# A change to a kernel

A Trainium2 kernel in raw Bass for eight cores. Each change is traced through the code before it is run; then its result is given, and at the end why.

## The inputs

From the reference program:

~~~python
D_MODEL = 1024
BATCH = 8
SEQ = 2048
DEPTH = 2
D_MIX = D_MODEL
DN_HEADS = 4
DN_DK = 128
DN_DV = 128
DN_CONV = 4
DN_CHUNK = 64
DN_WIDTH = DN_HEADS * DN_DV
DN_KEY_WIDTH = DN_HEADS * DN_DK
GLA_HEADS = 4
GLA_DK = 64
GLA_DV = 128
GLA_GATE_RANK = 16
GLA_TAU = 16.0
GLA_CHUNK = 16
GLA_WIDTH = GLA_HEADS * GLA_DV
GLA_KEY_WIDTH = GLA_HEADS * GLA_DK
IN_SIZES = (DN_KEY_WIDTH, DN_KEY_WIDTH, DN_WIDTH,
            DN_WIDTH,
            DN_HEADS, DN_HEADS,
            GLA_KEY_WIDTH, GLA_KEY_WIDTH, GLA_WIDTH,
            GLA_WIDTH,
            GLA_GATE_RANK)
D_IN_PROJ = 3 * 512 + 512 + 4 + 4 + 256 + 256 + 512 + 512 + 16
DEEPNORM_ALPHA = (2.0 * DEPTH) ** 0.25
DEEPNORM_BETA = (8.0 * DEPTH) ** -0.25
NORM_EPS = 1e-6
def setup_inputs(seed: int = 0) -> dict:
    key = jax.random.key(seed)
    ks = jax.random.split(key, 12)
    f32 = jnp.float32
    x = jax.random.normal(ks[0], (BATCH, SEQ, D_MODEL), f32)
    col_scale = jnp.concatenate([
        jnp.ones((2 * DN_KEY_WIDTH,), f32),
        jnp.full((DN_WIDTH,), DEEPNORM_BETA, f32),
        jnp.ones((DN_WIDTH + 2 * DN_HEADS + 2 * GLA_KEY_WIDTH,), f32),
        jnp.full((GLA_WIDTH,), DEEPNORM_BETA, f32),
        jnp.ones((GLA_WIDTH + GLA_GATE_RANK,), f32)])
    w_in = jax.random.normal(ks[1], (DEPTH, D_MODEL, D_IN_PROJ), f32) * (D_MODEL ** -0.5) * col_scale
    conv_w = jax.random.normal(ks[2], (DEPTH, DN_CONV, DN_KEY_WIDTH * 2 + DN_WIDTH), f32) * (DN_CONV ** -0.5)
    dn_a_log = jnp.log(jax.random.uniform(ks[3], (DEPTH, DN_HEADS), f32, 1.0, 16.0))
    dt = jnp.exp(jax.random.uniform(ks[4], (DEPTH, DN_HEADS), f32, math.log(1e-3), math.log(1e-1)))
    dn_dt_bias = dt + jnp.log(-jnp.expm1(-dt))
    gla_gate_w2 = jax.random.normal(ks[5], (DEPTH, GLA_GATE_RANK, GLA_KEY_WIDTH), f32) * (GLA_GATE_RANK ** -0.5)
    gla_gate_b = 0.1 * jax.random.normal(ks[6], (DEPTH, GLA_KEY_WIDTH), f32)
    dn_norm_g = 1.0 + 0.02 * jax.random.normal(ks[7], (DEPTH, DN_DV), f32)
    gla_norm_g = 1.0 + 0.02 * jax.random.normal(ks[8], (DEPTH, GLA_DV), f32)
    w_out = jax.random.normal(ks[9], (DEPTH, D_MIX, D_MODEL), f32) * (D_MIX ** -0.5) * DEEPNORM_BETA
    ln_g = 1.0 + 0.02 * jax.random.normal(ks[10], (DEPTH, D_MODEL), f32)
    ln_b = 0.02 * jax.random.normal(ks[11], (DEPTH, D_MODEL), f32)
    return {"x": x, "w_in": w_in, "conv_w": conv_w, "dn_a_log": dn_a_log,
            "dn_dt_bias": dn_dt_bias, "gla_gate_w2": gla_gate_w2, "gla_gate_b": gla_gate_b,
            "dn_norm_g": dn_norm_g, "gla_norm_g": gla_norm_g, "w_out": w_out,
            "ln_g": ln_g, "ln_b": ln_b}
~~~

## The kernel

This version passes the check below. Parts that the changes do not touch are left out, as marked.

~~~python
import contextlib
import numpy as np
import concourse.bass as bass
import concourse.mybir as mybir
from concourse.bass_utils import run_bass_kernel_spmd
F32 = mybir.dt.float32
F32R = mybir.dt.float32r
BF16 = mybir.dt.bfloat16
ALU = mybir.AluOpType
AF = mybir.ActivationFunctionType
T = 2048
D = 1024
KC = 8
DEPTH = 2
NCH = 16
NU = DEPTH * NCH
D_IN = 3608
ALPHA = (2.0 * DEPTH) ** 0.25
EPS = 1e-6
NEG = -30000.0
# ... lines 21 to 23 left out
SEMS = (
    "consts_ready", "params_in", "w8_in", "w2_in", "w8_ready", "nA_exp", "nA_ready", "dtb_ready", "gb_ready", "gain_ready",
    "ln_in", "xa_in0", "xa_in1", "xa_in2", "xa_in3", "xr_in0", "xr_in1", "stored0", "stored1",
    "a0_filled", "a0_read", "a1_filled", "a1_read",
    "halo_set", "halo_kept", "dgw_ready",
# ... lines 29 to 41 stand in the diff
def a_order(it):
    even = it % 2 == 0
    a1 = -2 <= it <= NU - 3
    a2 = 0 <= it < NU
    out = 1 <= it <= NU
    names = []
    def use(name, when):
        if when:
            names.append(name)
# ... lines 51 to 56 stand in the diff
    use("CV0", a1)
    use("PJ2", a1)
    use("CV1", a1)
# ... lines 60 to 73 left out
def build(layers):
    nc = bass.Bass("TRN2", target_bir_lowering=False)
    def din(name, shape):
# ... lines 77 to 83 stand in the diff
    gb_d = din("gate_b_t", [128, DEPTH, 2])
    gain_d = din("norm_g_t", [128, 2, DEPTH])
    w_out_d = din("w_out", [DEPTH, D, D])
# ... lines 87 to 90 left out
    with contextlib.ExitStack() as st:
        def sb(name, shape, dt=F32):
            return st.enter_context(nc.sbuf_tensor(name, list(shape), dt))
        S = {name: st.enter_context(nc.semaphore(name)) for name in SEMS}
        w_in = [st.enter_context(nc.semaphore("w_in%d" % i)) for i in range(NSLOT)]
        w = sb("w", [128, NSLOT, KC, 512], BF16)
        w8 = sb("w8", [128, DEPTH, KC, 24], BF16)
# ... lines 98 to 107 left out
        qhz = sb("qhz", [128, 2, 4, 256], BF16)
        kh = sb("kh", [128, 2, 2, 256], BF16)
        gA = sb("gA", [128, 512])
        gB = sb("gB", [128, 512])
        grT = sb("grT", [16, 256], BF16)
        sqs = sb("sqs", [128, 2, 4, 128], BF16)
        ET = sb("ET", [128, 4, 128])
        V = [sb("V%d" % i, [128, 4, 192]) for i in range(2)]
        BO = sb("BO", [128, 4, 64])
        T1s = sb("T1s", [64, 4, 64])
        Ms = sb("Ms", [64, 4, 64])
        TT = sb("TT", [128, 2, 4, 128], BF16)
        kG = sb("kG", [128, 4, 128], BF16)
        kdec = sb("kdec", [128, 2, 4, 128], BF16)
        vp = sb("vp", [128, 2, 4, 128], BF16)
        attn = sb("attn", [128, 2, 4, 128], BF16)
        wT = sb("wT", [128, 2, 4, 128], BF16)
# ... lines 125 to 130 left out
        oT = sb("oT", [128, 8, 128], BF16)
# ... lines 132 to 140 left out
        ident = sb("ident", [128, 128])
        ident_bf = sb("ident_bf", [128, 128], BF16)
        idc = sb("idc", [128, 64])
        maskLE = sb("maskLE", [128, 128])
        ones_f = sb("ones_f", [128, 1])
        ones_bf = sb("ones_bf", [128, 1], BF16)
        negU = sb("negU", [128, 128], BF16)
        zero3 = sb("zero3", [128, 2, 3])
        keep = sb("keep", [128, 512], BF16)
        convw = sb("convw", [128, DEPTH, 12, 4])
        alog = sb("alog", [128, DEPTH, 4])
        nA = sb("nA", [128, DEPTH, 4])
        dtb = sb("dtb", [128, DEPTH, 4])
        dtb16 = sb("dtb16", [128, DEPTH, 16])
        ngb = sb("ngb", [128, DEPTH, 2])
        gain = sb("gain", [128, 2, DEPTH])
# ... lines 157 to 163 left out
        neglbr = sb("neglbr", [128, 4])
        ein = sb("ein", [128, 12])
        cc = sb("cc", [128, 4])
        E = sb("E", [128, 3, 16])
        sq16 = sb("sq16", [128, 3, 4])
        ssq = sb("ssq", [128, 8])
        vv = sb("vv", [128, 8])
# ... lines 171 to 178 stand in the diff
        I = [ps("I0"), ps("I1")]
        P = ps("P")
        TB = ps("TB")
        RA = ps("RA")
        RO = ps("RO")
        def h4(ap):
            return ap.rearrange("p (h c) -> p h c", h=4)
        def h2(ap):
            return ap.rearrange("p (h c) -> p h c", h=2)
        def lev_bank(hf):
            return I[hf][:, 0:384].rearrange("p (h c) -> p h c", h=2)
        def col4(ap, width=128):
            return ap.unsqueeze(2).broadcast_to([128, 4, width])
# ... lines 192 to 195 left out
        def a_bank(name, it):
            return A[A_USE[name, it] % 2]
        def a_filled(name, it):
            k = A_USE[name, it]
            return S["a%d_filled" % (k % 2)], k // 2 + 1
# ... lines 201 to 203 left out
        def a_sem(name, it, what):
            return S["a%d_%s" % (A_USE[name, it] % 2, what)]
        def w_slab(l, s):
            return w[:, (NSLAB * l + s) % NSLOT]
        def w_loaded(l, s):
            i = NSLAB * l + s
            return w_in[i % NSLOT], 16 * (i // NSLOT + 1)
        def sp_prog(e):
            def params(out, in_):
                e.dma_start(out=out, in_=in_).then_inc(S["params_in"], 16)
            params(alog[:], alog_d.rearrange("l h -> (l h)").partition_broadcast(128))
# ... lines 215 to 222 stand in the diff
                    c = n % NCH
                    src = x_d if layer(n) == 0 else x1_d
# ... lines 225 to 243 left out
        def pool_prog(e):
            def tt(out, in0, in1, op):
                return e.tensor_tensor(out=out, in0=in0, in1=in1, op=op)
            def load_x(n):
                if not 0 <= n < NU:
                    return
                src = x_d if layer(n) == 0 else x1_d
                c = n % NCH
                if n >= 4:
                    e.wait_ge(*a_filled("XT", n - 8))
                if layer(n):
                    e.wait_ge(S["stored%d" % (c % 2)], 16 * (c // 2 + 1))
                e.dma_start(out=xa[:, n % 4, :], in_=src[c * 128:(c + 1) * 128, :]).then_inc(S["xa_in%d" % (n % 4)], 16)
            def load_w(l, s):
                if s < WO0_:
                    src = w_in_d[l].rearrange("(k p) c -> p k c", p=128)[:, :, SLAB_COLS[s]:SLAB_COLS[s] + 512]
                else:
                    src = w_out_d[l].rearrange("(k p) c -> p k c", p=128)[:, :, (s - WO0_) * 512:(s - WO0_ + 1) * 512]
                e.dma_start(out=w_slab(l, s), in_=src).then_inc(w_in[(NSLAB * l + s) % NSLOT], 16)
            def select(out, in_, base, cm, stp, cmp, fill, n=128):
                return e.affine_select(out=out, in_=in_, pattern=[[stp, n]], base=base, channel_multiplier=cm,
                                       compare_op=cmp, fill=fill)
# ... lines 266 to 280 stand in the diff
            e.memset(mhalf[:], -0.5)
# ... lines 282 to 315 stand in the diff
            def conv_of(u):
                b, i = divmod(u, 6)
                return ("CV%d" % (i % 4), 2 * b - 2 + i // 4)
            def halo_in(it, k):
                u = unit(it, k)
                b, i = divmod(u, 6)
                if u >= 2:
                    e.wait_ge(*a_filled(*conv_of(u - 2)))
# ... lines 324 to 338 left out
            def halo_out(it, k):
                u = unit(it, k)
                e.wait_ge(*a_read("PJ%d" % k, it))
                e.wait_ge(S["halo_set"], u + 1)
                e.tensor_copy(out=halo[:, u % 6], in_=raw[:, u % 2, :, 257:260]).then_inc(S["halo_kept"], 1)
            for it in range(FIRST, LAST + 1):
                n, r, m = it, it - 1, it + 1
                has_p, has_r, has_m = 0 <= n < NU, 0 <= r < NU, 0 <= m < NU
                a1 = -2 <= it <= NU - 3
# ... lines 348 to 353 stand in the diff
                if it == -2:
                    load_w(0, ZG_)
                    load_w(0, WO0_)
# ... lines 357 to 435 left out
                    e.tensor_copy(out=elast[:, b % 3], in_=src).then_inc(S["elast_ready"], 1)
                if 0 <= it + 2 < NU:
# ... lines 438 to 441 left out
                    kc = kT[:, (q // 2) % 2, :, chunk_sl(q)]
# ... lines 443 to 445 left out
                if has_r:
                    e.wait_ge(S["mv_ready"], r + 1)
                    e.tensor_scalar(out=ve, in0=mv[:, 1:2], scalar1=EPS, scalar2=None, op0=ALU.add).then_inc(S["ve_ready"], 1)
                    e.wait_ge(S["ve_ready"], r + 1)
                    tt(rstd, ve, mhalf[:, 0:1], ALU.pow).then_inc(S["rstd_ready"], 1)
        def pe_prog(e):
            def mm(out, lhsT, rhs, start=True, stop=True):
                return e.matmul(out, lhsT=lhsT, rhs=rhs, start=start, stop=stop)
            def a_free(name, it):
# ... lines 455 to 461 stand in the diff
                    s, c0 = (K_, Q_)[k // 2], (k % 2) * 256
                    if k == 0:
# ... lines 464 to 479 stand in the diff
                name = "CV%d" % k
                e.wait_ge(S["dgw_ready"], u + 1)
                e.wait_ge(S["halo_set"], u + 1)
                e.wait_ge(*a_read("PJ%d" % k, it))
                a_free(name, it)
                bank = a_bank(name, it)
# ... lines 486 to 489 left out
                ins.then_inc(a_sem(name, it, "filled"), 1)
            def token_major(name, it, s):
# ... lines 492 to 495 left out
                bank = a_bank(name, it)
# ... lines 497 to 499 left out
                ins.then_inc(a_sem(name, it, "filled"), 1)
            def out_proj(it, half, k0, k1):
                r = it - 1
                l = layer(r)
# ... lines 504 to 513 stand in the diff
                    ins.then_inc(a_sem(name, it, "filled"), 1)
            def level(n, lev):
# ... lines 516 to 522 stand in the diff
                        e.wait_ge(S["x0_ready"], n + 1)
                    elif lev > 2:
                        e.wait_ge(S["x_ready"], 10 * n + 2 * (lev - 3) + hf + 1)
                    out = lev_bank(hf)
                    for i in range(2):
                        h = 2 * hf + i
                        for lo in (0, 64):
                            p = slice(lo, lo + 64)
                            c0, c1 = (64, 128) if lev == 1 else (128, 192) if lev >= 5 else (64, 192)
                            ins = mm(out[p, i, c0:c1], src[p, h, 0:64], src[p, h, c0:c1])
                        if lev <= 5:
                            for lo in (0, 64):
# ... lines 535 to 552 stand in the diff
                                 start=False, stop=(h == 3))
                    ins.then_inc(S["et_filled"], 1)
# ... lines 555 to 566 stand in the diff
                        ins = mm(RA[:, c], wT[:, r % 2, h, :], S_bf[:, h, :], start=False, stop=True)
                    ins.then_inc(S["z_filled"], 1)
                if has_m:
                    b = m // 2
                    if it == -1:
                        e.wait_ge(S["w8_ready"], 1)
                    e.wait_ge(*a_read("XT", m - 4))
                    a_free("SM", it)
                    bank = a_bank("SM", it)
# ... lines 576 to 583 left out
                if has_p:
                    e.wait_ge(*a_read("CV3", 2 * (n // 2) - 2))
                    if n:
                        e.wait_ge(S["tt_ready"], n)
# ... lines 588 to 590 left out
                    for h in range(4):
# ... lines 592 to 601 stand in the diff
                    for h in range(4):
# ... lines 603 to 609 stand in the diff
                        if has_p:
                            e.wait_ge(S["et_ready"], n + 1)
                        for h in range(4):
                            ins = mm(P[:, h * 128:(h + 1) * 128], kdec[:, r % 2, h, :], zb[:, h, :])
                        ins.then_inc(S["S_filled"], 1)
# ... lines 615 to 634 stand in the diff
                    bank = a_bank("CUM", it)
                    mm(bank[:, 0:4], maskLE[:], g4[:])
                    mm(bank[:, 4:8], ones_f[:].broadcast_to([128, 128]), g4[:]).then_inc(a_sem("CUM", it, "filled"), 1)
                if a1:
                    pj(it, 1)
                if has_r:
                    e.wait_ge(S["ot_ready"], r + 1)
# ... lines 642 to 649 stand in the diff
                    for pr in range(2):
# ... lines 651 to 657 stand in the diff
                    e.wait_ge(S["ktok_ready"], r + 1)
# ... lines 659 to 687 left out
                if has_r:
# ... lines 689 to 691 left out
                    tb = TB[:].bitcast(BF16)
# ... lines 693 to 707 left out
                if has_p:
                    e.wait_ge(S["x_ready"], 10 * n + 10)
# ... lines 710 to 713 left out
                    ins.then_inc(S["mt_filled"], 1)
                if has_r:
                    out_proj(it, 1, 4, KC)
# ... lines 717 to 723 stand in the diff
                        ins = mm(bank[0:16, 0:256], w8[:, b // 8, kc, 8:24], xT[:, b % 3, kc, :],
                                 start=(kc == 0), stop=(kc == KC - 1))
                    ins.then_inc(a_sem("GR", it, "filled"), 1)
                if has_p:
                    e.wait_ge(S["mt_ready"], n + 1)
                    for h in range(4):
                        ins = mm(I[0][0:64, 256 + h * 64:256 + (h + 1) * 64], T1s[:, h, :], Ms[:, h, :])
                    ins.then_inc(S["x12_filled"], 1)
                if it <= NU - 5:
# ... lines 733 to 735 left out
                    bank = a_bank("XT", it)[:].bitcast(BF16)
# ... lines 737 to 739 left out
                if a1 and even:
                    b = it // 2 + 1
                    if it == -2:
                        e.wait_ge(S["w2_in"], 16 * DEPTH)
                    e.wait_ge(*a_read("GR", it))
                    a_free("GT", it)
                    bank = a_bank("GT", it)
                    for pr in range(2):
                        ins = mm(bank[:, pr * 256:(pr + 1) * 256], w2[:, b // 8, pr * 128:(pr + 1) * 128], grT[:])
                    ins.then_inc(a_sem("GT", it, "filled"), 1)
# ... lines 750 to 760 stand in the diff
                return e.activation(out=out, in_=in_, func=func, **kw)
            def evac(name, it, out, in_, func, **kw):
                e.wait_ge(*a_filled(name, it))
                return act(out, in_, func, **kw).then_inc(a_sem(name, it, "read"), 1)
# ... lines 765 to 773 left out
            def lu(n, lev):
                for hf in range(2):
# ... lines 776 to 799 stand in the diff
                        e.wait_ge(S["gb_ready"], 1)
                    else:
                        e.wait_ge(S["elast_ready"], b)
                    bank = a_bank("GT", it - 1)
                    for pr in range(2):
# ... lines 805 to 810 stand in the diff
                if has_m:
                    e.wait_ge(*a_read("SM", it))
                    act(e8[:], sm16[:, 0:8], AF.Exp).then_inc(S["e8_ready"], 1)
                    e.wait_ge(S["e8_ready"], m + 1)
                    act(sp8[:], e8[:], AF.Ln, bias=1.0).then_inc(S["sp_ready"], 1)
                    act(lnk[:], sm16[:, 8:12], AF.Ln).then_inc(S["lnk_ready"], 1)
                if gates:
                    e.wait_ge(*a_read("GT", it - 1))
                    act(gA[:], gA[:], AF.Ln, bias=1.0).then_inc(S["lf_ready"], 1)
                if a1:
                    raw_evac(it, 0)
# ... lines 822 to 830 stand in the diff
                    e.wait_ge(*a_read("CUM", it))
                    act(E[:, m % 3, 0:12], ein[:], AF.Exp).then_inc(S["E_ready"], 1)
                if gates:
                    e.wait_ge(S["gcum_ready"], b + 1)
# ... lines 835 to 845 stand in the diff
                    for h in range(4):
# ... lines 847 to 866 left out
                if has_r:
                    l = layer(r)
                    e.wait_ge(S["oT_filled"], r + 1)
# ... lines 870 to 876 stand in the diff
                if a1 and even:
                    silu(it, 2)
                    silu(it, 3)
                if has_p:
                    e.wait_ge(S["mt_filled"], n + 1)
                    e.copy(out=T1s[:], in_=h4(I[0][0:64, 0:256]))
                    e.copy(out=Ms[:], in_=h4(I[1][0:64, 0:256])).then_inc(S["mt_ready"], 1)
# ... lines 884 to 887 left out
                if has_p:
                    e.wait_ge(S["x12_filled"], n + 1)
                    act(TT[0:64, n % 2, :, 64:128], h4(I[0][0:64, 256:512]), AF.Copy, scale=-1.0).then_inc(S["tt_ready"], 1)
                if it <= NU - 5:
                    x4 = it + 4
                    src = a_bank("XT", it)[:].bitcast(BF16).rearrange("p (k c) -> p k c", k=KC)
# ... lines 894 to 900 stand in the diff
            def stt(out, in0, sc, in1, op0, op1):
                return e.scalar_tensor_tensor(out=out, in0=in0, scalar=sc, in1=in1, op0=op0, op1=op1)
            def raw_evac(it, k):
                u = 6 * (it // 2 + 1) + (k if it % 2 == 0 else 4 + k)
                name = "PJ%d" % k
                e.wait_ge(*a_filled(name, it))
                if u >= 2:
                    e.wait_ge(S["halo_kept"], u - 1)
                e.tensor_copy(out=raw[:, u % 2, :, 4:260], in_=h2(a_bank(name, it)[:, :])).then_inc(a_sem(name, it, "read"), 1)
            def x_add(n, lev):
                for hf in range(2):
# ... lines 912 to 916 left out
                    tt(V[lev % 2][:, hs, 128:192], V[(lev - 1) % 2][:, hs, 128:192], lev_bank(hf)[:, :, 128:192],
                       ALU.add).then_inc(S["x_ready"], 1)
            def norm_centre(r):
# ... lines 920 to 922 left out
                stt(z, z, mv[:, 0:1], lng[:], ALU.subtract, ALU.mult).then_inc(S["ln_centred"], 1)
            def norm_scale(r):
                z = xr[:, r % 2, :]
# ... lines 926 to 936 stand in the diff
                a1 = -2 <= it <= NU - 3
                even = it % 2 == 0
# ... lines 939 to 944 stand in the diff
                if has_p:
                    e.wait_ge(S["kk_filled"], n + 1)
                    e.wait_ge(S["ets_ready"], n + 1)
                    kk = h4(I[0][:, :])
                    tt(V[0][0:64, :, 64:128], kk[0:64, :, 0:64], ETs[0:64, :, 0:64], ALU.mult)
# ... lines 950 to 976 stand in the diff
                    e.wait_ge(S["E_ready"], r + 1)
                    if has_p:
                        e.wait_ge(S["bo_ready"], n + 1)
                    if r:
                        e.wait_ge(S["ogD_ready"], r)
                    tt(ot[:], h4(RO[:, :]), col4(Ec[:, 0:4]), ALU.mult).then_inc(S["o1_scaled"], 1)
# ... lines 983 to 988 left out
                    else:
# ... lines 990 to 992 left out
                        for h in range(4):
# ... lines 994 to 999 stand in the diff
                    e.wait_ge(S["ga_filled"], r + 1)
                    tt(ag[:], h4(RA[:, :]), maskLE[:].unsqueeze(1).broadcast_to([128, 4, 128]), ALU.mult).then_inc(S["ga_ready"], 1)
                    if r:
                        e.wait_ge(S["gS_ready"], r)
                    if last_r:
                        e.memset(R32[:], 0.0).then_inc(S["R_ready"], 1)
# ... lines 1006 to 1020 left out
                if gates:
                    e.wait_ge(S["ep_ready"], b + 1)
                    e.wait_ge(*a_filled("PJ2", it))
                    bank = a_bank("PJ2", it)
# ... lines 1025 to 1062 left out
                        stt(z, z, ALPHA, a_bank(name, it)[:, :], ALU.mult, ALU.add).then_inc(a_sem(name, it, "read"), 1)
# ... lines 1064 to 1079 left out
def _prep_inputs(inputs, b):
    f = lambda a: np.ascontiguousarray(np.asarray(a, dtype=np.float32))
# ... lines 1082 to 1088 stand in the diff
        "gate_b_t": f(np.asarray(inputs["gla_gate_b"]).reshape(DEPTH, 2, 128).transpose(2, 0, 1)),
        "norm_g_t": f(np.stack([np.asarray(inputs["dn_norm_g"]).T, np.asarray(inputs["gla_norm_g"]).T], axis=1)),
# ... lines 1091 to 1100 left out
~~~

## The check

Each version is built for the chip and then run in the instruction-level simulator with its race detector on. The run must end, and the outputs must be finite and agree with the reference within bounds. A version can fail by a data race, a semaphore race, a deadlock, NaN or inf, wrong values, a read of memory that it has not written, or a refusal by the build. The simulator fills memory that was never written with NaN and refuses most reads of bytes that still belong to an earlier tile.

## Change 1, to the kernel above

~~~diff
--- before.py
+++ after.py
@@ -29,13 +29,13 @@
     "sq_ready", "e8_ready", "sp_ready", "lnk_ready", "g_ready", "neglbr_ready", "cc_ready", "E_ready",
     "et_filled", "et_ready", "ets_ready", "o1_filled", "z_filled", "z_ready", "kk_filled", "qk_filled", "tr_filled",
     "kvp_ready", "u_ready", "x0_ready", "sq16_ready", "bo_ready", "attn_ready", "S_filled", "o2_filled", "o1_scaled", "ot_ready", "S32_ready", "Sbf_ready",
-    "ltr_filled", "l_ready", "bt_ready", "lev_filled", "lu_ready", "x_ready", "mt_filled", "mt_ready", "x12_filled", "tt_ready",
+    "ltr_filled", "l_ready", "lev_filled", "lu_ready", "x_ready", "mt_filled", "mt_ready", "x12_filled", "tt_ready",
     "w_filled", "wT_ready",
     "ga_filled", "ga_ready", "ktr_filled", "ktok_ready", "kv_filled", "R_ready", "gS_ready", "go_filled",
     "ssqD_ready", "ssqG_ready", "vD_ready", "vG_ready", "rsD_ready", "rsG_ready", "ogD_ready", "ogG_ready",
-    "oT_filled", "oT_ready",
+    "oT_filled", "oTd_ready", "oT_ready",
     "bn_ready", "mv_ready", "ve_ready", "rstd_ready", "ln_centred", "ln_done",
-    "lf_ready", "gcum_ready", "ep_ready", "en_ready", "elast_ready", "state_zero", "ones_ready", "ident_ready",
+    "lf_ready", "gcum_ready", "ep_ready", "en_ready", "elast_ready", "state_zero", "ones_ready", "ident_ready", "identbf_ready", "keep_ones",
 )
 SLAB_COLS = (512, 0, 1024, 2056, 2568, 1536, 3080)
 K_, Q_, V_, GQK_, VG_, Z_, ZG_, WO0_, WO1_ = range(NSLAB)
@@ -51,6 +51,7 @@
     use("SM", -1 <= it < NU - 1)
     use("PJ0", a1)
     use("VG", a2)
+    use("BT", a2)
     use("CUM", -1 <= it < NU - 1)
     use("PJ1", a1)
     use("Z", a2)
@@ -77,7 +78,7 @@
         return nc.dram_tensor(name, list(shape), F32, kind="ExternalInput").ap()
     x_d = din("x", [T, D])
     w_in_d = din("w_in", [DEPTH, D, D_IN])
-    conv_d = din("conv_wt", [DEPTH, 1536, 4])
+    conv_d = din("conv_wt", [128, DEPTH, 12, 4])
     alog_d = din("dn_a_log", [DEPTH, 4])
     dtb_d = din("dn_dt_bias", [DEPTH, 4])
     w2_d = din("gla_gate_w2", [DEPTH, 16, 256])
@@ -171,8 +172,8 @@
         rs = sb("rs", [128, 8])
         elast = sb("elast", [128, 3, 2, 2])
         bn = sb("bn", [128, 2, 6])
-        moments = sb("moments", [128, 4])
-        mv, ve, rstd = moments[:, 0:2], moments[:, 2:3], moments[:, 3:4]
+        moments = sb("moments", [128, 5])
+        mv, ve, rstd, warm = moments[:, 0:2], moments[:, 2:3], moments[:, 3:4], moments[:, 4:5]
         def ps(name):
             return st.enter_context(nc.psum_tensor(name, [128, 512], F32))
         A = [ps("A0"), ps("A1")]
@@ -215,8 +216,7 @@
             params(dtb[:], dtb_d.rearrange("l h -> (l h)").partition_broadcast(128))
             params(ngb[:], gb_d)
             params(gain[:], gain_d)
-            for l in layers:
-                params(convw[:, l], conv_d[l].rearrange("(n p) j -> p n j", p=128))
+            params(convw[:], conv_d)
             e.wait_ge(*w_loaded(0, GQK_))
             for n in range(NU + 2):
                 if n < NU:
@@ -266,15 +266,36 @@
             load_x(0)
             load_x(1)
             load_w(0, K_)
+            def constants():
+                e.memset(ET[:, 0, :], 0.0)
+                e.memset(ET[:, 2, :], 1.0).then_inc(S["ones_ready"], 1)
+                e.wait_ge(S["ones_ready"], 1)
+                select(ident[:], ET[:, 2, :], 0, -1, 1, ALU.is_equal, 0.0)
+                select(maskLE[:], ET[:, 2, :], 0, -1, 1, ALU.is_ge, 0.0)
+                select(ET[:, 1, :], ET[:, 0, :], 0, -1, 1, ALU.is_ge, NEG).then_inc(S["ident_ready"], 1)
+                e.wait_ge(S["ident_ready"], 1)
+                e.tensor_copy(out=ident_bf[:], in_=ident[:]).then_inc(S["identbf_ready"], 1)
+            def scaled_params():
+                e.tensor_copy(out=dtb16[:, :, 4:8], in_=dtb[:]).then_inc(S["dtb_ready"], 1)
+                e.tensor_scalar(out=ngb[:], in0=ngb[:], scalar1=-1.0, scalar2=None, op0=ALU.mult).then_inc(S["gb_ready"], 1)
+                e.tensor_scalar(out=gain[:], in0=gain[:], scalar1=128.0 ** 0.5, scalar2=None,
+                                op0=ALU.mult).then_inc(S["gain_ready"], 1)
+                e.wait_ge(S["nA_exp"], 1)
+                e.tensor_scalar(out=nA[:], in0=nA[:], scalar1=-1.0, scalar2=None, op0=ALU.mult).then_inc(S["nA_ready"], 1)
+                e.wait_ge(S["w8_in"], 32 * DEPTH)
+                e.tensor_scalar(out=w8[:, :, :, 0:4], in0=w8[:, :, :, 0:4], scalar1=-1.0, scalar2=None,
+                                op0=ALU.mult).then_inc(S["w8_ready"], 1)
+                e.wait_ge(S["nA_ready"], 1)
+            constants()
+            load_w(0, Q_)
+            load_x(2)
+            load_w(0, V_)
+            load_x(3)
             for l in layers:
                 wl = w_in_d[l].rearrange("(k p) c -> p k c", p=128)
                 e.dma_start(out=w8[:, l, :, 0:8], in_=wl[:, :, 2048:2056]).then_inc(S["w8_in"], 16)
                 e.dma_start(out=w8[:, l, :, 8:24], in_=wl[:, :, 3592:3608]).then_inc(S["w8_in"], 16)
                 e.dma_start(out=w2[:, l, :], in_=w2_d[l]).then_inc(S["w2_in"], 16)
-            load_w(0, Q_)
-            load_x(2)
-            load_w(0, V_)
-            load_x(3)
             load_w(0, GQK_)
             e.memset(ones_f[:], 1.0)
             e.memset(zero3[:], 0.0)
@@ -282,34 +303,18 @@
             e.memset(epsG[:], 128.0 * EPS)
             e.memset(keep[:], 1.0)
             e.memset(ones_bf[:], 1.0)
-            e.memset(ET[:, 0, :], 0.0)
-            e.memset(ET[:, 2, :], 1.0).then_inc(S["ones_ready"], 1)
-            e.wait_ge(S["ones_ready"], 1)
-            select(ident[:], ET[:, 2, :], 0, -1, 1, ALU.is_equal, 0.0)
-            select(maskLE[:], ET[:, 2, :], 0, -1, 1, ALU.is_ge, 0.0)
-            select(ET[:, 1, :], ET[:, 0, :], 0, -1, 1, ALU.is_ge, NEG)
+            e.memset(dtb16[:, :, 0:4], 0.0)
+            e.memset(dtb16[:, :, 8:16], EPS)
+            e.tensor_copy(out=negU[:], in_=ET[:, 1, :])
+            tt(idc[:], ident[:, 0:64], ident[:, 64:128], ALU.add).then_inc(S["keep_ones"], 1)
+            e.wait_ge(S["keep_ones"], 1)
             for j in range(4):
                 e.memset(keep[:, j * 128:j * 128 + 1], 0.0)
-            e.memset(qhz[:], 0.0)
             e.memset(TT[:], 0.0)
             e.memset(S_bf[:], 0.0)
             e.memset(gS[:], 0.0)
-            e.memset(dtb16[:, :, 0:4], 0.0)
-            e.memset(dtb16[:, :, 8:16], EPS).then_inc(S["ident_ready"], 1)
-            e.wait_ge(S["ident_ready"], 1)
-            e.tensor_copy(out=ident_bf[:], in_=ident[:])
-            e.tensor_copy(out=negU[:], in_=ET[:, 1, :])
-            tt(idc[:], ident[:, 0:64], ident[:, 64:128], ALU.add).then_inc(S["consts_ready"], 1)
-            e.wait_ge(S["params_in"], 16 * (4 + DEPTH))
-            e.tensor_copy(out=dtb16[:, :, 4:8], in_=dtb[:]).then_inc(S["dtb_ready"], 1)
-            e.tensor_scalar(out=ngb[:], in0=ngb[:], scalar1=-1.0, scalar2=None, op0=ALU.mult).then_inc(S["gb_ready"], 1)
-            e.tensor_scalar(out=gain[:], in0=gain[:], scalar1=128.0 ** 0.5, scalar2=None, op0=ALU.mult).then_inc(S["gain_ready"], 1)
-            e.wait_ge(S["nA_exp"], 1)
-            e.tensor_scalar(out=nA[:], in0=nA[:], scalar1=-1.0, scalar2=None, op0=ALU.mult).then_inc(S["nA_ready"], 1)
-            e.wait_ge(S["w8_in"], 32 * DEPTH)
-            e.tensor_scalar(out=w8[:, :, :, 0:4], in0=w8[:, :, :, 0:4], scalar1=-1.0, scalar2=None,
-                            op0=ALU.mult).then_inc(S["w8_ready"], 1)
-            e.wait_ge(S["nA_ready"], 1)
+            e.memset(qhz[:], 0.0).then_inc(S["consts_ready"], 1)
+            e.wait_ge(S["params_in"], 16 * 5)
             def unit(it, k):
                 b = it // 2 + 1
                 return 6 * b + (k if it % 2 == 0 else 4 + k)
@@ -348,6 +353,8 @@
                 even = it % 2 == 0
                 if it > FIRST:
                     load_x(it + 7)
+                if it == -1:
+                    scaled_params()
                 if it == -3:
                     load_w(0, VG_)
                     load_w(0, Z_)
@@ -455,7 +462,7 @@
                 k = A_USE[name, it]
                 if k >= 2:
                     e.wait_ge(S["a%d_read" % (k % 2)], k // 2)
-            def pj(it, k):
+            def pj(it, k, h0=0, h1=2):
                 b = it // 2 + 1
                 l = b // 8
                 if it % 2 == 0:
@@ -464,16 +471,18 @@
                         e.wait_ge(*a_read("XT", 2 * b - 3))
                 else:
                     s, c0 = (V_, GQK_)[k // 2], (k % 2) * 256
-                if k % 2 == 0:
-                    e.wait_ge(*w_loaded(l, s))
-                a_free("PJ%d" % k, it)
+                if h0 == 0:
+                    if k % 2 == 0:
+                        e.wait_ge(*w_loaded(l, s))
+                    a_free("PJ%d" % k, it)
                 bank = a_bank("PJ%d" % k, it)
                 ws = w_slab(l, s)
-                for hh in range(2):
+                for hh in range(h0, h1):
                     for kc in range(KC):
                         ins = mm(bank[:, hh * 256:(hh + 1) * 256], ws[:, kc, c0 + hh * 128:c0 + (hh + 1) * 128],
                                  xT[:, b % 3, kc, :], start=(kc == 0), stop=(kc == KC - 1))
-                ins.then_inc(a_sem("PJ%d" % k, it, "filled"), 1)
+                if h1 == 2:
+                    ins.then_inc(a_sem("PJ%d" % k, it, "filled"), 1)
             def conv(it, k):
                 b = it // 2 + 1
                 u = 6 * b + (k if it % 2 == 0 else 4 + k)
@@ -504,10 +513,12 @@
                 name = "OP%d" % half
                 bank = a_bank(name, it)
                 if k0 == 0:
-                    e.wait_ge(S["oT_ready"], r + 1)
+                    e.wait_ge(S["oTd_ready"], r + 1)
                     e.wait_ge(*w_loaded(l, WO0_ + half))
                     a_free(name, it)
                 for kc in range(k0, k1):
+                    if kc == 4:
+                        e.wait_ge(S["oT_ready"], r + 1)
                     ins = mm(bank[:, :], oT[:, kc, :], w_slab(l, WO0_ + half)[:, kc, :],
                              start=(kc == 0), stop=(kc == KC - 1))
                 if k1 == KC:
@@ -516,7 +527,9 @@
                 src = V[(lev - 1) % 2]
                 for hf in range(2):
                     if lev == 1:
-                        e.wait_ge(S["l_ready"], 2 * n + hf + 1)
+                        e.wait_ge(S["l_ready"], n + 1)
+                        if hf:
+                            e.wait_ge(S["attn_ready"], n + 1)
                     else:
                         e.wait_ge(S["lu_ready"], 10 * n + 2 * (lev - 2) + hf + 1)
                     if lev == 2:
@@ -535,18 +548,21 @@
                                 p = slice(lo, lo + 64)
                                 ins = mm(out[p, i, 0:64], src[p, h, 64:128], src[p, h, 0:64])
                     ins.then_inc(S["lev_filled"], 1)
-            e.wait_ge(S["consts_ready"], 1)
+            e.wait_ge(S["identbf_ready"], 1)
             for it in range(FIRST, LAST + 1):
                 n, r, m = it, it - 1, it + 1
                 has_p, has_r, has_m = 0 <= n < NU, 0 <= r < NU, 0 <= m < NU
                 a1 = -2 <= it <= NU - 3
                 even = it % 2 == 0
+                if it == -1:
+                    e.wait_ge(S["consts_ready"], 1)
                 nb, ns = (n // 2) % 2, chunk_sl(n)
                 rb, rsl = (r // 2) % 2, chunk_sl(r)
                 last_r = r % NCH == NCH - 1
                 if has_p:
                     e.wait_ge(S["g_ready"], n + 1)
-                    e.wait_ge(S["wT_ready"], n)
+                    if r >= 1:
+                        e.wait_ge(S["R_ready"], r)
                     mm(P[:, :], ident_bf[:], negU[:].unsqueeze(1).broadcast_to([128, 4, 128]), start=True, stop=False)
                     for h in range(4):
                         ins = mm(P[:, h * 128:(h + 1) * 128], g4[:, h:h + 1].broadcast_to([128, 128]), maskLE[:],
@@ -555,12 +571,11 @@
                 if has_r:
                     if r:
                         e.wait_ge(S["Sbf_ready"], r)
-                        e.wait_ge(S["ogG_ready"], r)
                         e.wait_ge(S["ga_ready"], r)
+                    e.wait_ge(S["wT_ready"], r + 1)
                     for h in range(4):
                         ins = mm(RO[:, h * 128:(h + 1) * 128], qT[:, rb, h, rsl], S_bf[:, h, :])
                     ins.then_inc(S["o1_filled"], 1)
-                    e.wait_ge(S["wT_ready"], r + 1)
                     for h in range(4):
                         c = slice(h * 128, (h + 1) * 128)
                         mm(RA[:, c], TT[:, r % 2, h, :], vp[:, r % 2, h, :], start=True, stop=False)
@@ -592,10 +607,10 @@
                         ins = mm(I[1][:, h * 128:(h + 1) * 128], kT[:, nb, h, ns], qT[:, nb, h, ns])
                     ins.then_inc(S["qk_filled"], 1)
                     e.wait_ge(*a_read("CV1", 2 * (n // 2) - 1))
-                    if n:
-                        e.wait_ge(S["bt_ready"], n)
                     if r >= 1:
                         e.wait_ge(S["oT_ready"], r)
+                    elif n:
+                        e.wait_ge(S["kvp_ready"], n)
                     tb = TB[:].bitcast(BF16)
                     for h in range(4):
                         e.transpose(tb[:, h * 128:(h + 1) * 128], kT[:, nb, h, ns], ident_bf[:])
@@ -603,7 +618,7 @@
                         ins = e.transpose(tb[:, 512 + h * 128:512 + (h + 1) * 128], vT[:, nb, h, ns], ident_bf[:])
                     ins.then_inc(S["tr_filled"], 1)
                 if a1:
-                    pj(it, 0)
+                    pj(it, 0, 0, 1)
                 if has_r:
                     e.wait_ge(S["z_ready"], r + 1)
                     if not last_r:
@@ -615,20 +630,22 @@
                     for h in range(4):
                         ins = mm(RA[:, h * 128:(h + 1) * 128], attn[:, r % 2, h, :], zb[:, h, :])
                     ins.then_inc(S["o2_filled"], 1)
+                if a1:
+                    pj(it, 0, 1, 2)
                 if has_p:
                     token_major("VG", it, VG_)
                     e.wait_ge(S["u_ready"], n + 1)
-                    e.wait_ge(S["bo_ready"], n + 1)
-                    e.wait_ge(S["attn_ready"], n + 1)
-                    for h in range(4):
-                        out = lev_bank(h // 2)
+                    for h in range(4):
                         for lo in (0, 64):
                             p = slice(lo, lo + 64)
-                            mm(out[p, h % 2, 0:64], V[0][p, h, 64:128], idc[p, :])
-                    e.wait_ge(S["kvp_ready"], n + 1)
-                    for h in range(4):
-                        ins = mm(TB[64:128, h * 64:(h + 1) * 64], BO[0:64, h, :], idc[0:64, :])
+                            ins = mm(I[0][p, h * 64:(h + 1) * 64], V[0][p, h, 64:128], idc[p, :])
                     ins.then_inc(S["ltr_filled"], 1)
+                    e.wait_ge(S["bo_ready"], n + 1)
+                    a_free("BT", it)
+                    bank = a_bank("BT", it)
+                    for h in range(4):
+                        ins = mm(bank[64:128, h * 64:(h + 1) * 64], BO[0:64, h, :], idc[0:64, :])
+                    ins.then_inc(a_sem("BT", it, "filled"), 1)
                 if has_m:
                     e.wait_ge(S["g_ready"], m + 1)
                     a_free("CUM", it)
@@ -642,8 +659,11 @@
                     for h in range(4):
                         ins = mm(RA[:, h * 128:(h + 1) * 128], kh[:, rb, h // 2, rsl], qhz[:, rb, h, rsl])
                     ins.then_inc(S["ga_filled"], 1)
+                if has_p:
+                    level(n, 1)
+                if has_r:
                     if has_p:
-                        e.wait_ge(S["bt_ready"], n + 1)
+                        e.wait_ge(S["kvp_ready"], n + 1)
                     else:
                         e.wait_ge(S["oT_ready"], r)
                     tb = TB[:].bitcast(BF16)
@@ -651,7 +671,6 @@
                         ins = e.transpose(tb[:, pr * 128:(pr + 1) * 128], kh[:, rb, pr, rsl], ident_bf[:])
                     ins.then_inc(S["ktr_filled"], 1)
                 if has_p:
-                    level(n, 1)
                     token_major("Z", it, Z_)
                 if has_r and not last_r:
                     e.wait_ge(S["S32_ready"], r + 1)
@@ -717,7 +736,7 @@
                 if a1 and even:
                     b = it // 2 + 1
                     if it == -2:
-                        e.wait_ge(S["w8_ready"], 1)
+                        e.wait_ge(S["w8_in"], 32 * DEPTH)
                     a_free("GR", it)
                     bank = a_bank("GR", it)
                     for kc in range(KC):
@@ -750,11 +769,10 @@
                 if has_p:
                     e.wait_ge(S["tt_ready"], n + 1)
                     e.wait_ge(S["kvp_ready"], n + 1)
-                    e.wait_ge(S["et_ready"], n + 1)
-                    if has_r and not last_r:
-                        e.wait_ge(S["R_ready"], r + 1)
-                    for h in range(4):
-                        ins = mm(P[:, h * 128:(h + 1) * 128], kG[:, h, :], TT[:, n % 2, h, :])
+                    if has_r:
+                        e.wait_ge(S["ogG_ready"], r + 1)
+                    for h in range(4):
+                        ins = mm(RO[:, h * 128:(h + 1) * 128], kG[:, h, :], TT[:, n % 2, h, :])
                     ins.then_inc(S["w_filled"], 1)
         def act_prog(e):
             def act(out, in_, func, **kw):
@@ -776,24 +794,19 @@
                     e.wait_ge(S["lev_filled"], 12 * n + 2 * (lev - 1) + hf + 1)
                     c1 = 128 if lev < 5 else 64
                     e.copy(out=V[lev % 2][:, 2 * hf:2 * hf + 2, 0:c1], in_=lev_bank(hf)[:, :, 0:c1]).then_inc(S["lu_ready"], 1)
-            e.wait_ge(S["params_in"], 16 * (4 + DEPTH))
-            act(nA[:], alog[:], AF.Exp).then_inc(S["nA_exp"], 1)
-            e.wait_ge(S["consts_ready"], 1)
+            def table(func):
+                act(warm, ones_f[:], func)
             for it in range(FIRST, LAST + 1):
                 n, r, m = it, it - 1, it + 1
                 has_p, has_r, has_m = 0 <= n < NU, 0 <= r < NU, 0 <= m < NU
                 a1 = -2 <= it <= NU - 3
                 even = it % 2 == 0
+                if it == -1:
+                    e.wait_ge(S["params_in"], 16 * 5)
+                    act(nA[:], alog[:], AF.Exp).then_inc(S["nA_exp"], 1)
+                    e.wait_ge(S["consts_ready"], 1)
                 gates = a1 and not even
                 b = it // 2 + 1
-                if has_p:
-                    e.wait_ge(S["et_filled"], n + 1)
-                    e.wait_ge(S["cc_ready"], n + 1)
-                    if n:
-                        e.wait_ge(S["attn_ready"], n)
-                    for h in range(4):
-                        ins = act(ET[:, h, :], P[:, h * 128:(h + 1) * 128], AF.Exp, bias=cc[:, h:h + 1])
-                    ins.then_inc(S["et_ready"], 1)
                 if gates:
                     e.wait_ge(*a_filled("GT", it - 1))
                     if b == 0:
@@ -805,6 +818,14 @@
                         ins = act(gA[:, pr * 256:(pr + 1) * 256], bank[:, pr * 256:(pr + 1) * 256], AF.Exp, scale=-1.0,
                                   bias=ngb[:, b // 8, pr:pr + 1])
                     ins.then_inc(a_sem("GT", it - 1, "read"), 1)
+                if has_p:
+                    e.wait_ge(S["et_filled"], n + 1)
+                    e.wait_ge(S["cc_ready"], n + 1)
+                    if n:
+                        e.wait_ge(S["attn_ready"], n)
+                    for h in range(4):
+                        ins = act(ET[:, h, :], P[:, h * 128:(h + 1) * 128], AF.Exp, bias=cc[:, h:h + 1])
+                    ins.then_inc(S["et_ready"], 1)
                 if has_r:
                     e.wait_ge(S["z_filled"], r + 1)
                     e.copy(out=zb[:], in_=h4(RA[:, :])).then_inc(S["z_ready"], 1)
@@ -822,9 +843,8 @@
                 if has_p:
                     evac("VG", it, vG[:, n % 2, :], a_bank("VG", it)[:, :], AF.Copy)
                     e.wait_ge(S["ltr_filled"], n + 1)
-                    for hf in range(2):
-                        e.copy(out=V[0][:, 2 * hf:2 * hf + 2, 0:64], in_=lev_bank(hf)[:, :, 0:64]).then_inc(S["l_ready"], 1)
-                    e.copy(out=BO[64:128], in_=h4(TB[64:128, 0:256])).then_inc(S["bt_ready"], 1)
+                    e.copy(out=V[0][:, :, 0:64], in_=h4(I[0][:, 0:256])).then_inc(S["l_ready"], 1)
+                    evac("BT", it, BO[64:128], h4(a_bank("BT", it)[64:128, 0:256]), AF.Copy)
                 if has_m:
                     e.wait_ge(S["lnk_ready"], m + 1)
                     act(E[:, m % 3, 12:16], lnk[:], AF.Exp, scale=0.5)
@@ -835,11 +855,13 @@
                     act(gA[:], gB[:], AF.Exp, scale=-1.0 / 16.0).then_inc(S["ep_ready"], 1)
                     e.wait_ge(S["ep_ready"], b + 1)
                     act(gB[:], gB[:], AF.Exp, scale=1.0 / 16.0).then_inc(S["en_ready"], 1)
+                if has_p:
+                    lu(n, 1)
                 if has_r:
                     e.wait_ge(S["ktr_filled"], r + 1)
                     e.copy(out=ktok[:], in_=TB[:].bitcast(BF16)[:, 0:256]).then_inc(S["ktok_ready"], 1)
                 if has_p:
-                    lu(n, 1)
+                    table(AF.Silu)
                     evac("Z", it, zD[:, n % 2], h4(a_bank("Z", it)[:, :]), AF.Silu)
                 if has_r:
                     e.wait_ge(S["ot_ready"], r + 1)
@@ -870,7 +892,7 @@
                     if r == 0:
                         e.wait_ge(S["gain_ready"], 1)
                     tb = TB[:].bitcast(BF16).rearrange("p (h c) -> p h c", h=8)
-                    act(oT[:, 0:4, :], tb[:, 0:4, :], AF.Copy, scale=gain[:, 0, l:l + 1])
+                    act(oT[:, 0:4, :], tb[:, 0:4, :], AF.Copy, scale=gain[:, 0, l:l + 1]).then_inc(S["oTd_ready"], 1)
                     act(oT[:, 4:8, :], tb[:, 4:8, :], AF.Copy, scale=gain[:, 1, l:l + 1]).then_inc(S["oT_ready"], 1)
                 if has_p:
                     lu(n, 5)
@@ -894,7 +916,8 @@
                     evac("XT", it, xT[:, (x4 // 2) % 3, :, chunk_sl(x4)], src, AF.Copy)
                 if has_p:
                     e.wait_ge(S["w_filled"], n + 1)
-                    act(wT[:, n % 2], h4(P[:, :]), AF.Copy, scale=-1.0).then_inc(S["wT_ready"], 1)
+                    act(wT[:, n % 2], h4(RO[:, :]), AF.Copy, scale=-1.0).then_inc(S["wT_ready"], 1)
+                    table(AF.Exp)
         def dve_prog(e):
             def tt(out, in0, in1, op):
                 return e.tensor_tensor(out=out, in0=in0, in1=in1, op=op)
@@ -926,11 +949,9 @@
                 e.wait_ge(S["rstd_ready"], r + 1)
                 e.wait_ge(S["ln_centred"], r + 1)
                 stt(z, z, rstd, lnb[:], ALU.mult, ALU.add).then_inc(S["ln_done"], 1)
-            e.wait_ge(S["consts_ready"], 1)
             e.memset(S32[:], 0.0)
             e.memset(R32[:], 0.0).then_inc(S["state_zero"], 1)
             e.wait_ge(S["state_zero"], 1)
-            e.wait_ge(S["dtb_ready"], 1)
             for it in range(FIRST, LAST + 1):
                 n, r, m = it, it - 1, it + 1
                 has_p, has_r, has_m = 0 <= n < NU, 0 <= r < NU, 0 <= m < NU
@@ -939,6 +960,9 @@
                 last_r = r % NCH == NCH - 1
                 gates = a1 and not even
                 b = it // 2 + 1
+                if it == -1:
+                    e.wait_ge(S["consts_ready"], 1)
+                    e.wait_ge(S["dtb_ready"], 1)
                 if has_m:
                     e.wait_ge(*a_filled("SM", it))
                     tt(sm16[:], a_bank("SM", it)[:, 0:16], dtb16[:, layer(m), :], ALU.add).then_inc(a_sem("SM", it, "read"), 1)
@@ -950,27 +974,6 @@
                     tt(V[0][64:128, :, 64:128], kk[64:128, :, 64:128], ETs[64:128, :, 64:128],
                        ALU.mult).then_inc(S["u_ready"], 1)
                     tt(BO[0:64], kk[0:64, :, 64:128], ETs[0:64, :, 64:128], ALU.mult).then_inc(S["bo_ready"], 1)
-                    Ec = E[:, n % 3]
-                    tb = TB[:].bitcast(BF16)
-                    e.wait_ge(S["tr_filled"], n + 1)
-                    e.wait_ge(S["E_ready"], n + 1)
-                    tt(kG[:], h4(tb[:, 0:512]), col4(Ec[:, 0:4]), ALU.mult)
-                    tt(kdec[:, n % 2], h4(tb[:, 0:512]), col4(Ec[:, 8:12]), ALU.mult)
-                    tt(vp[:, n % 2], h4(tb[:, 512:1024]), col4(Ec[:, 12:16]), ALU.mult).then_inc(S["kvp_ready"], 1)
-                    e.wait_ge(S["qk_filled"], n + 1)
-                    tt(attn[:, n % 2], h4(I[1][:, :]), ET[:], ALU.mult).then_inc(S["attn_ready"], 1)
-                if has_m:
-                    e.wait_ge(*a_filled("CUM", it))
-                    e.wait_ge(S["neglbr_ready"], m + 1)
-                    bank = a_bank("CUM", it)
-                    stt(cc[:], bank[:, 0:4], -1.0, neglbr[:], ALU.mult, ALU.subtract).then_inc(S["cc_ready"], 1)
-                    e.tensor_copy(out=ein[:, 0:8], in_=bank[:, 0:8])
-                    e.wait_ge(S["cc_ready"], m + 1)
-                    tt(ein[:, 8:12], bank[:, 4:8], cc[:], ALU.add).then_inc(a_sem("CUM", it, "read"), 1)
-                if gates:
-                    e.wait_ge(S["lf_ready"], b + 1)
-                    e.tensor_tensor_scan(out=gB[:], data0=keep[:], data1=gA[:], initial=0.0, op0=ALU.mult,
-                                         op1=ALU.add).then_inc(S["gcum_ready"], 1)
                 if has_r:
                     Ec = E[:, r % 3]
                     e.wait_ge(S["o1_filled"], r + 1)
@@ -994,6 +997,28 @@
                             c = slice(h * 128, (h + 1) * 128)
                             ins = stt(S32[:, h, :], S32[:, h, :], Ec[:, 4 + h:5 + h], P[:, c], ALU.mult, ALU.add)
                         ins.then_inc(S["S32_ready"], 1)
+                if has_p:
+                    Ec = E[:, n % 3]
+                    tb = TB[:].bitcast(BF16)
+                    e.wait_ge(S["tr_filled"], n + 1)
+                    e.wait_ge(S["E_ready"], n + 1)
+                    tt(kG[:], h4(tb[:, 0:512]), col4(Ec[:, 0:4]), ALU.mult)
+                    tt(kdec[:, n % 2], h4(tb[:, 0:512]), col4(Ec[:, 8:12]), ALU.mult)
+                    tt(vp[:, n % 2], h4(tb[:, 512:1024]), col4(Ec[:, 12:16]), ALU.mult).then_inc(S["kvp_ready"], 1)
+                    e.wait_ge(S["qk_filled"], n + 1)
+                    tt(attn[:, n % 2], h4(I[1][:, :]), ET[:], ALU.mult).then_inc(S["attn_ready"], 1)
+                if has_m:
+                    e.wait_ge(*a_filled("CUM", it))
+                    e.wait_ge(S["neglbr_ready"], m + 1)
+                    bank = a_bank("CUM", it)
+                    stt(cc[:], bank[:, 0:4], -1.0, neglbr[:], ALU.mult, ALU.subtract).then_inc(S["cc_ready"], 1)
+                    e.tensor_copy(out=ein[:, 0:8], in_=bank[:, 0:8])
+                    e.wait_ge(S["cc_ready"], m + 1)
+                    tt(ein[:, 8:12], bank[:, 4:8], cc[:], ALU.add).then_inc(a_sem("CUM", it, "read"), 1)
+                if gates:
+                    e.wait_ge(S["lf_ready"], b + 1)
+                    e.tensor_tensor_scan(out=gB[:], data0=keep[:], data1=gA[:], initial=0.0, op0=ALU.mult,
+                                         op1=ALU.add).then_inc(S["gcum_ready"], 1)
                 if a1:
                     raw_evac(it, 1)
                 if has_r:
@@ -1082,7 +1107,7 @@
     return {
         "x": f(inputs["x"][b]),
         "w_in": f(inputs["w_in"]),
-        "conv_wt": f(np.transpose(np.asarray(inputs["conv_w"]), (0, 2, 1))),
+        "conv_wt": f(np.asarray(inputs["conv_w"]).reshape(DEPTH, 4, 12, 128).transpose(3, 0, 2, 1)),
         "dn_a_log": f(inputs["dn_a_log"]),
         "dn_dt_bias": f(inputs["dn_dt_bias"]),
         "gla_gate_w2": f(inputs["gla_gate_w2"]),
~~~

### Trace

1. Hunks in order.
- SEMS: `bt_ready` goes; `oTd_ready`, `identbf_ready`, `keep_ones` come.
- `a_order`: a use "BT" between VG and CUM, moving the parity of A0/A1.
- `conv_d`, `_prep_inputs`, `params(convw[:], conv_d)`: host layout, one DMA.
- `moments` grows to 5 columns (`warm`).
- Pool prologue: `constants()`, `scaled_params()`, DMA order, `consts_ready` at the `qhz` memset, waits of `16 * 5`.
- PE `pj` split in halves; `out_proj` waits `oTd_ready`, then `oT_ready` at kc 4; `level` 1 waits `l_ready` n+1 and `attn_ready` for hf 1.
- PE main loop: P waits `R_ready`; RO waits `wT_ready`; TB waits `oT_ready` or `kvp_ready`; L transposes into I[0][:, 0:256]; BO transposes into BT's bank; level 1 before ktr; GR waits `w8_in`; w goes to RO.
- ACT: late prologue waits, gates before ET, one L copy, BT evacuation, lu 1 before ktok, two `table` calls.
- DVE: late waits; has_r block ahead of kvp/attn/CUM/scan.

2. Parameters. alog, dtb, ngb, gain and convw make five DMAs, so 80 is the full total. The transpose (DEPTH, 4, 12, 128) to (128, DEPTH, 12, 4) matches `convw` and the old `(n p) j -> p n j`. Closed.

3. Pool constants. ident, maskLE and ET[:, 1] are selected behind `ones_ready`; `ident_bf` and `negU` are copied behind `ident_ready`. The zeros in `keep` come behind `keep_ones`. PE's early work waits `identbf_ready`; at it=-1 PE, ACT and DVE wait `consts_ready`, which the last memset (`qhz`) increments after the ones before it, keep's zeros included. Closed for the printed uses; the early uses in left-out lines are not judged.

4. `scaled_params()` runs on Pool at it=-1 and waits `nA_exp`, which ACT issues at the top of its it=-1. ACT gets there after its it=-2, whose Pool needs lie in Pool's it=-2 or before. The gates branch at it=-1 waits `gb_ready`, issued by Pool ahead of its `nA_exp` wait. GR at it=-2 reads w8 columns 8:24 after all `32 * DEPTH` arrivals, while Pool later rewrites columns 0:4, so the bytes are disjoint. SM still waits `w8_ready`. No cycle.

5. A banks. PE order is SM, PJ0 (both halves in one bank), VG, BT, CUM, PJ1, as in `a_order`. At a middle trip with a1, BT's `a_free` waits PJ0's read (ACT `raw_evac(it, 0)`), CUM waits VG's, PJ1 waits BT's. ACT evacuates PJ0, VG, BT in that order, with `ltr_filled` before BT, and PE issues ltr before BT. The second PJ0 half opens with start=True in other columns when the first is complete, so cleared bits harm nothing. Closed.

6. P. At it, the et matmuls wait `R_ready` r for r >= 1: the previous chunk's R update, or the memset in the last_r branch. The R update follows `S32_ready` through kv. At it=1 no such wait is made, but PE passed `u_ready` 1 at it=0, behind `ets_ready`, whose ETs is made from ET after ACT read P. The line making `ets_ready` is left out; the name and the read of ETs support this.

7. RO. w waits `ogG_ready` r+1, then writes RO; ACT reads it and increments `wT_ready`; the next o1 waits `wT_ready` r+1 before writing RO. At it=0 nothing precedes w there. At it=32, r=31, the wait of 32 is met by n=31. Closed.

8. TB. ktr waits `kvp_ready` n+1, the last reader of k/v transposes now that BO has left. tr at it=1 waits `kvp_ready` 1, at it=2 `oT_ready` 1. Closed.

9. DVE reorder. has_r needs o1, o2 and S from PE, all issued before PE's wait on `attn_ready` in level 1. kvp writes kG after `tr_filled`, issued after the previous w matmuls, and the Trainium skill's TensorE page says matmuls complete in program order. No cycle.

10. `warm`. ACT writes it twice an iteration. The Silu write precedes ACT increments that lead through PE to `w_filled`, waited before the Exp one; the Exp write precedes the next `et_ready`, which leads to `ltr_filled`. Column 4 overlaps neither mv, ve nor rstd. `ones_f` is ready by `consts_ready`.

11. I[0]. kk fills I[0], four heads of 128 columns. DVE reads it three times:
`tt(V[0][0:64, :, 64:128], kk[0:64, :, 0:64], ...)`,
`tt(V[0][64:128, :, 64:128], kk[64:128, :, 64:128], ...).then_inc(S["u_ready"], 1)`,
`tt(BO[0:64], kk[0:64, :, 64:128], ...).then_inc(S["bo_ready"], 1)`.
PE formerly waited `u_ready`, `bo_ready` and `attn_ready` before any L transpose. It now waits `u_ready` n+1 alone, and issues
`ins = mm(I[0][p, h * 64:(h + 1) * 64], V[0][p, h, 64:128], idc[p, :])`.
The `bo_ready` wait stands after this loop, ahead of the read of BO.

12. Does something else order the third read before that write? For lo=0, h=1 writes I[0] partitions 0:64, columns 64:128; the BO instruction reads exactly partitions 0:64, columns 64:128 for head 0. h=3 writes columns 192:256, which the BO instruction reads for head 1. `u_ready` fires on completion of the second DVE instruction, so it says nothing of the third. The earlier PE waits at this trip are `z_ready` (ACT), `et_ready` (ACT), the A-bank frees (PJ0's and VG's, whose predecessors at this trip are at most SM, read by DVE before kk) and older counts. Lines of `token_major` are left out, but it stood before the old `bo_ready` wait too and its visible role is the VG slab. In the printed lines none carries this trip's `bo_ready`.

13. First trip: n=0, DVE finishes u, `u_ready`=1, PE may write I[0] while BO is still reading. The same holds for n=1 and n=31. Besides the shared bytes, it is TensorE writing and VectorE reading one bank and quadrant at once, which the PSUM page of the Trainium skill gives as a `PSUM_COLLISION`, to be guarded by bank × quadrant.

14. Hf 1 of level 1 is guarded by `attn_ready`, and hf 0 by `l_ready`; the latter follows the ACT copy of I[0][:, 0:256]. By then `bo_ready` has been waited on PE through BT. These close, and only the L transposes are exposed.

15. Ranking: the unordered pair of BO's read and the L transposes' write of I[0] exists from it=0 on every schedule. No earlier cycle or unwritten read was found. Changed BO values would be a consequence of the same pair. The forecast is a data race on PSUM I[0].

Verdict before the run: it fails with a data race (chance of passing: 6 in 100).

### Result

The version failed with a data race.

~~~text
PsumBankConflict: PSUM bank conflict (core 0): PE WRITE(I0) and the earlier DVE READ(I0) both use PSUM bank 2, partitions 0-31, and nothing orders them: the earlier instruction is DVE instruction #17 and engine PE is only synchronized with DVE instructions through #16.
Prior Instruction I-13961 : DVE TensorTensor out=[dt.float32@BO_set:[[256, 64], [1, 256]]] in=[dt.float32@I0_set+64:[[512, 64], [128, 4], [1, 64]], dt.float32@ot_set+64:[[512, 64], [128, 4], [1, 64]]] op=AluOpType.mult  update:S[bo_ready]++1
Current Instruction I-413 :  PE Matmult out=[dt.float32@I0_set:[[512, 64], [1, 64]]] in=[dt.float32@idc_set:[[64, 64], [1, 64]], dt.float32@V0_set+64:[[768, 64], [1, 64]]] start_tensor_calc=True stop_tensor_calc=True tile_size=(64, 64) tile_position=(0, 0) 
~~~

## Trying a fix

Step 12 found this. The prior instruction, DVE #17, is the BO product that updates `bo_ready`; PE is synchronized only through #16, the `u_ready` product. The current Matmult is the h=0, lo=0 transpose into I0. The `bo_ready` wait must precede that loop.

~~~diff
--- before.py
+++ after.py
@@ -636,4 +636,5 @@
                     token_major("VG", it, VG_)
                     e.wait_ge(S["u_ready"], n + 1)
+                    e.wait_ge(S["bo_ready"], n + 1)
                     for h in range(4):
                         for lo in (0, 64):
@@ -641,5 +642,4 @@
                             ins = mm(I[0][p, h * 64:(h + 1) * 64], V[0][p, h, 64:128], idc[p, :])
                     ins.then_inc(S["ltr_filled"], 1)
-                    e.wait_ge(S["bo_ready"], n + 1)
                     a_free("BT", it)
                     bank = a_bank("BT", it)
~~~

With both waits ahead of the loop, all three DVE reads of I[0] end before PE rewrites it, and the later read of BO stays guarded. DVE issues the BO product directly after the `u_ready` one, with no wait between, so no cycle arises, and counts stay n + 1. I[1] keeps `attn_ready`. The remaining risk is a fault the early stop hid, in the DVE reorder, the `warm` writes or left-out lines. Chance of passing: 80 in 100.

The patched version passed the check.

The run confirms that with `bo_ready` waited for before the transposes the whole check passes, though the patched version was not run on a chip. The patch cures the fault. It gives up only the possible overlap of the BO product with the L transposes; the change's removal of `attn_ready` from that place stays. The passing run also showed no further fault in the DVE reorder, the `warm` writes or the left-out lines, as far as the simulator shows.

## Why change 1 failed

The deciding rule is on the PSUM page of the Trainium skill: a TensorE write and a VectorE read of one bank and quadrant must be ordered, whether or not they share bytes. Where they overlap in time, the chip raises `PSUM_COLLISION` and the read may return wrong data, so the version could go wrong on a chip too; it was not run on one. Before the change, PE waited for `u_ready`, `bo_ready` and `attn_ready` ahead of all these transposes.

The trace in hindsight. The forecast cause is the reported one. Steps 11 and 12 decided it, and their overlaps hold when recounted. The reported pair is the `h` = 0 transpose, a bank conflict without shared bytes, which step 13 covers. Step 6 leaned on the left-out line that makes `ets_ready`, and step 12 on left-out lines of `token_major`; the message settles the second, as it shows no order that carries PE past the second read. The patched version supports the other closings in the simulator only. The trace named no second fault, and the passing run showed none.

To carry over. When a change moves a PSUM output into a bank whose old contents several instructions read, or moves or drops waits there, check that the write is ordered after the last read of that bank and quadrant on each other engine that reads it. Any wait that carries this order will do; the increment of an earlier read on the same queue does not carry it.
